# A change to a kernel

A Trainium2 kernel in raw Bass. Each change is traced through the code before it is run; then its result is given, and at the end why.

## The inputs

From the reference program:

~~~python
D_MODEL = 1024
BATCH = 1
SEQ = 1024
DEPTH = 2
GRID_W = 64
HEAD_DIM = D_MODEL // 16
GROUP_W = 4 * HEAD_DIM
MIX_WIDTH = 4 * GROUP_W
N_HEADS_A = 4
N_KV_A = 2
GQA_GROUP = N_HEADS_A // N_KV_A
N_HEADS_B = 4
MLA_Q_RANK = 3 * HEAD_DIM
MLA_KV_RANK = 2 * HEAD_DIM
MLA_NOPE = HEAD_DIM
MLA_ROPE = HEAD_DIM // 2
MLA_V = HEAD_DIM
N_HEADS_C = 4
DIFF_QK = HEAD_DIM // 2
DIFF_V = HEAD_DIM
N_HEADS_D = 4
NA_ROWS_MAX = 8
NA_COLS = 16
D_FF = 4 * D_MODEL
Q_BLOCK = 128
ROPE_BASE = 10000.0
EPS = 1e-6
A_COLS = (N_HEADS_A + 2 * N_KV_A) * HEAD_DIM
B_COLS = MLA_Q_RANK + MLA_KV_RANK + MLA_ROPE
C_COLS = 3 * GROUP_W
D_COLS = 3 * GROUP_W
IN_COLS = A_COLS + B_COLS + C_COLS + D_COLS
SPLITS = (A_COLS, A_COLS + B_COLS, A_COLS + B_COLS + C_COLS)
kernel_name = 'hybrid_parallel_heads_encoder'
_drawn_inputs = setup_inputs
def setup_inputs(seed: int = 0) -> dict:
    key = jax.random.key(seed)
    ks = jax.random.split(key, 26)
    L = DEPTH
    def dense(k, fan_in, fan_out):
        return jax.random.normal(k, (L, fan_in, fan_out), jnp.float32) * fan_in ** -0.5
    def gain(k, dim):
        return 1.0 + 0.02 * jax.random.normal(k, (L, dim), jnp.float32)
    def small(k, shape, sc):
        return sc * jax.random.normal(k, shape, jnp.float32)
    return {
        'x': jax.random.normal(ks[0], (BATCH, SEQ, D_MODEL), jnp.float32),
        'norm_mix_pre': gain(ks[1], D_MODEL),
        'norm_mix_post': gain(ks[2], D_MODEL),
        'norm_mlp_pre': gain(ks[3], D_MODEL),
        'norm_mlp_post': gain(ks[4], D_MODEL),
        'w_in': dense(ks[5], D_MODEL, IN_COLS),
        'a_q_norm': gain(ks[6], HEAD_DIM),
        'a_k_norm': gain(ks[7], HEAD_DIM),
        'b_cq_norm': gain(ks[8], MLA_Q_RANK),
        'b_ckv_norm': gain(ks[9], MLA_KV_RANK),
        'b_w_uq': dense(ks[10], MLA_Q_RANK, N_HEADS_B * (MLA_NOPE + MLA_ROPE)),
        'b_w_ukv': dense(ks[11], MLA_KV_RANK, N_HEADS_B * (MLA_NOPE + MLA_V)),
        'c_lambda_q1': small(ks[12], (L, DIFF_QK), 0.1),
        'c_lambda_k1': small(ks[13], (L, DIFF_QK), 0.1),
        'c_lambda_q2': small(ks[14], (L, DIFF_QK), 0.1),
        'c_lambda_k2': small(ks[15], (L, DIFF_QK), 0.1),
        'd_rel_bias': small(ks[16], (L, N_HEADS_D, 2 * NA_ROWS_MAX - 1, 2 * NA_COLS - 1), 0.1),
        'g_out_a': gain(ks[17], GROUP_W),
        'g_out_b': gain(ks[18], GROUP_W),
        'g_out_c': gain(ks[19], DIFF_V),
        'g_out_d': gain(ks[20], GROUP_W),
        'w_out': dense(ks[21], MIX_WIDTH, D_MODEL),
        'w_up': dense(ks[22], D_MODEL, D_FF),
        'w_down': dense(ks[23], D_FF, D_MODEL),
    }
def setup_inputs(seed=0):
    import zlib
    import numpy as np
    out = dict(_drawn_inputs(seed))
    spreads = {}
    factors = {'norm_mix_post': 2.98,
     'norm_mlp_pre': 3.546,
     'norm_mlp_post': 3.646,
     'a_q_norm': 7.639,
     'a_k_norm': 7.103,
     'b_cq_norm': 8.0,
     'b_ckv_norm': 3.879,
     'c_lambda_q2': 3.657,
     'c_lambda_k2': 2.975,
     'g_out_a': 5.992,
     'g_out_b': 6.314,
     'g_out_c': 8.0,
     'g_out_d': 6.119}
    for name, (base, spread) in spreads.items():
        noise = np.random.default_rng([zlib.crc32(name.encode()), seed]).standard_normal(out[name].shape)
        drawn = base * np.exp(spread * noise) if base else spread * noise
        out[name] = __import__('jax').numpy.asarray(drawn.astype(out[name].dtype))
    for name, factor in factors.items():
        out[name] = (out[name] * factor).astype(out[name].dtype)
    return out
~~~

## The kernel

This version passes the check below. Parts that the changes do not touch are left out, as marked.

~~~python
from contextlib import ExitStack
import itertools
import math
import numpy as np
import concourse.bass as bass
from concourse import mybir
ALU = mybir.AluOpType
ACT = mybir.ActivationFunctionType
AX_X = mybir.AxisListType.X
F32 = mybir.dt.float32
F32R = mybir.dt.float32r
P = 128
SEQ, D, DEPTH = 1024, 1024, 2
NT = SEQ // P
KT = D // P
HALF = 512
HD = 64
GRID_W = 64
NHEAD = 4
B_Q, B_KV, B_ROPE = 3 * HD, 2 * HD, HD // 2
# ... lines 21 to 25 left out
NA_R, NA_C = 8, 16
REL_C = 2 * NA_C - 1
REL_R = 2 * NA_R - 1
# ... lines 29 to 32 left out
REL_PAD = 256
REL_ROW = REL_N + 2 * REL_PAD
GRID_H = SEQ // GRID_W
STRIP = P // GRID_H
# ... lines 37 to 95 left out
def build(nc, a, out):
    with ExitStack() as ctx:
        S = Sems(ctx, nc)
# ... lines 99 to 112 left out
        h_hi = sb(ctx, "h_hi", [P, KT, SEQ], F32R)
# ... lines 114 to 165 left out
        def front_stage(w, vec, wa_h, wa_l, opening):
            TURN_LAG, VALUE_LAG = 2, 4
            N_ALL = NHEAD * NT
# ... lines 169 to 171 left out
            with ExitStack() as c, nc.Block() as block:
# ... lines 173 to 192 left out
                nmax = cm.take("nmax_c", [P, 2 * N_ALL])
                z = cm.take("z_c", [P, 2, N_ALL])
                rz = cm.take("rz_c", [P, 2, N_ALL])
                weight = cm.take("weight_c", [P, N_ALL])
# ... lines 197 to 206 left out
                vt = arena((80, 88)).take("v_out", [P, 2, 2 * NHEAD, P], F32R)
                a_raw = [arena(span).take(f"a_row_raw{j}", [P, A_FIRST // 2, HALF]) for j, span in enumerate(((28, 34), (36, 42)))]
                u_ps = ps(c, "u_ps_p", [P, 4, HALF])
                t_ps = ps(c, "t_ps_p", [P, 4, HALF])
# ... lines 211 to 220 left out
                def x_turned(t):
                    return pair_of_banks(t_ps, 2 * (t % 2))
                def unit_out(u):
                    return pair_of_banks(u_ps, 2 * u) if u < 2 else pair_of_banks(t_ps, 0)
                def unit_scale(u):
                    return 1.0 if u % 2 else c_scale[:, u // 2:u // 2 + 1] if u < 4 else -HD ** -0.5
                def s_ps(r):
                    return pair_of_banks(u_ps, 2 * r)
# ... lines 229 to 235 stand in the diff
                    return (slice(None), n // 2 % 2, slice(b * NT // 2, (b + 1) * NT // 2),
                            slice(n % 2 * P, (n % 2 + 1) * P))
# ... lines 238 to 253 stand in the diff
                    return a_raw[r // 3][:, r % 3, :]
                @block.sync
                def _(sp):
# ... lines 257 to 275 left out
                    def spill_fill(i):
                        sp.wait_ge(S["fill_lo"], i + 1)
                        spill_half(LEAD + i // 2, i % 2)
# ... lines 279 to 362 left out
                    spill_fill(0)
                    unit(6)
                    spill_fill(1)
                    spill_fill(2)
# ... lines 367 to 382 stand in the diff
                        sp.wait_ge(S[f"spilled{j}"], 32 * UNITS)
                    for j in range(2):
                        sp.wait_ge(S[f"c_spilled{j}"], 16 * NHEAD // 2)
# ... lines 386 to 435 left out
                def _(pe):
# ... lines 437 to 469 left out
                    for i in range(4 if opening else 2, NT):
                        if i >= 4:
                            pe.wait_ge(S["row_taken"], i - 3)
                        for k in range(KT):
                            row_product(i, k)
                    for u in range(LEAD):
                        pe.wait_ge(S["w_lo"], u + 1)
                        if u < 2:
                            pe.wait_ge(S["row_taken"], NT - 2 + 2 * u)
                        for k in range(KT):
                            last = part_products(unit_out(u), u_h[u % 3][:, k, :], u_l[u % 3][:, k, :], h_hi[:, k, :],
                                                 h_lo[:, k, :], k == 0, k == KT - 1)
                        last.then_inc(S["gemm_done"], 1)
                    def fill(i, lo, hi):
# ... lines 484 to 491 stand in the diff
                            last = nc.tensor.matmul(fill_ps(i), wt[u % 3][:, k, :], x_[:, k, half(i)], start=(at == 0),
                                                    stop=(at == 3 * KT - 1))
                        if hi == 3 * KT:
                            last.then_inc(S["fill_done"], 1)
                    def scores(n, r):
# ... lines 497 to 499 left out
                        else:
                            pe.wait_ge(S["exp_done"], 2 * n + r - 1)
                        if t == 0 and r == 0:
                            pe.wait_ge(S[f"head_landed{h % 2}"], 16 * 9 * (h // 2 + 1))
                        for at in (0, HALF):
                            last = nc.tensor.matmul(s_ps(r)[:, at:at + HALF], ops[h % 2]["q_s"][:, r, tokens(t)],
                                                    ops[h % 2]["k_s"][:, r, at:at + HALF], start=True, stop=True)
                        last.then_inc(S["scores_done"], 1)
                    def turn(n, b):
# ... lines 509 to 514 left out
                        transposes(pe, t_ps[:, b, :], lambda k: first[:, n % 3, (4 * b + k) * P:(4 * b + k + 1) * P], 4) \
                            .then_inc(S["ptr_done"], 1)
                    def values(g, part):
                        if part == 0:
                            pe.wait_ge(S["pt_lo"], 4 * g + 4)
                            if g == 0:
                                pe.wait_ge(S["fill_lo"], 2)
# ... lines 522 to 555 left out
                def _(act):
                    def row_high(r):
# ... lines 558 to 561 left out
                        nc.scalar.activation(wv_h[:, r, :], row_source(r), ACT.Copy).then_inc(S["row_hi"], 1)
                    def a_row_high(r):
# ... lines 564 to 568 left out
                        nc.scalar.activation(wa_h[:, r, :], a_source(r), ACT.Copy).then_inc(S["row_hi"], 1)
# ... lines 570 to 576 left out
                    def unit_weight_high(u):
# ... lines 578 to 582 left out
                        nc.scalar.activation(u_h[u % 3][:, :, :], u_raw[:, :, :], ACT.Copy).then_inc(S["w_hi"], 1)
                    def unit_high(u):
# ... lines 585 to 593 left out
                        nc.scalar.activation(st_h[:, :], unit_out(u), ACT.Copy, scale=unit_scale(u)).then_inc(S["hi_done"], 1)
                    def fill_high(i):
                        u = LEAD + i // 2
                        act.wait_ge(S["fill_done"], i + 1)
                        act.wait_ge(S[f"spilled{i % 2}"], 32 * u)
                        nc.scalar.activation(st_h[:, half(i)], fill_ps(i), ACT.Copy, scale=unit_scale(u)) \
                            .then_inc(S["fill_hi"], 1)
# ... lines 601 to 608 left out
                    def h_high(t):
                        act.wait_ge(S["x_turned"], t + 1)
                        nc.scalar.activation(h_hi[:, :, tokens(t)], by_feature(x_turned(t)),
                                             ACT.Copy).then_inc(S["h_hi_done"], 1)
# ... lines 613 to 633 left out
                    def exponential(n, r):
# ... lines 635 to 641 left out
                        nc.scalar.activation(dst, s_ps(r), ACT.Exp, scale=-1.0, bias=nmax[:, e:e + 1],
                                             accum_out=z[:, r, n:n + 1]).then_inc(S["exp_done"], 1)
                    def scale_sum(n):
                        if n == 0:
                            act.wait_ge(S["lam_done"], 1)
                        act.wait_ge(S["exp_done"], 2 * n + 1)
                        nc.scalar.activation(weight[:, n:n + 1], z[:, 0, n:n + 1], ACT.Copy, scale=lam) \
                            .then_inc(S["lam_scaled"], 1)
                    def high(n, b):
# ... lines 651 to 653 left out
                        nc.scalar.activation(pt_h[place(n, b)], turned(b), ACT.Copy).then_inc(S["pt_hi"], 1)
                    def lift(g):
# ... lines 656 to 658 left out
                        nc.scalar.activation(ot[:, :], ot_ps, ACT.Copy).then_inc(S["ot_done"], 1)
# ... lines 660 to 674 left out
                    unit_high(0)
                    unit_weight_high(3)
                    unit_high(1)
# ... lines 678 to 690 stand in the diff
                            exponential(n + 1, 0)
                        if 0 <= n - TURN_LAG < N_ALL:
                            high(n - TURN_LAG, 1)
                        if n + 1 < N_ALL:
# ... lines 695 to 701 left out
                        if n == N_ALL + 1:
                            a_row_high(0)
                        if n == N_ALL + 2:
# ... lines 705 to 707 left out
                def _(dve):
# ... lines 709 to 713 left out
                    def value_low(t):
                        dve.wait_ge(S["v_hi"], t + 1)
                        nc.vector.tensor_tensor(vt[:, t % 2, :, HD:P], u_ps[:, t % 4, :].rearrange("p (h d) -> p h d", d=HD),
                                                vt[:, t % 2, :, 0:HD], ALU.subtract).then_inc(S["v_lo"], 1)
                        dve.wait_ge(S["v_lo"], t + 1)
                        dve.sem_inc(S["row_taken"], 1)
# ... lines 720 to 724 left out
                    def unit_low(u):
                        dve.wait_ge(S["hi_done"], u + 1)
                        low_part(st_l[:, :], unit_out(u), st_h[:, :], u).then_inc(S["lo_done"], 1)
                    def fill_low(i):
                        dve.wait_ge(S["fill_hi"], i + 1)
                        low_part(st_l[:, half(i)], fill_ps(i), st_h[:, half(i)], LEAD + i // 2).then_inc(S["fill_lo"], 1)
# ... lines 731 to 765 left out
                    def weigh(n):
                        dve.wait_ge(S["exp_done"], 2 * n + 2)
# ... lines 768 to 790 left out
                    dve.wait_ge(S["lam_exp"], 1)
                    after(nc.vector.tensor_tensor(lam, ls[:, 1:2], ls[:, 0:1], ALU.subtract))
                    after(nc.vector.tensor_tensor(lam, lam, li[:, 0:1], ALU.subtract))
# ... lines 794 to 807 stand in the diff
                            maximum(n + 1, 1)
                        s = n - VALUE_LAG
                        if s >= 1 and s % 2 == 0:
                            divide(s // 2 - 1)
                        if 0 <= n - TURN_LAG < N_ALL:
# ... lines 813 to 815 left out
        def rows_stage(w, vec, wq, wkv, A, B, w1_h, w1_l):
# ... lines 817 to 820 left out
            with ExitStack() as c, nc.Block() as block:
                bw = arena((64, 80))
                bw_h = bw.take("bh_w_h", [P, 3, NHEAD, P], F32R)
                bw_l = bw.take("bh_w_l", [P, 3, NHEAD, P], F32R)
# ... lines 825 to 831 left out
                at = arena((104, 128))
                gc_q = at.take("cos_q", [P, NT, HD])
                gs_q = at.take("sin_q", [P, NT, HD])
                gc_k = at.take("cos_k", [P, NT, HD])
                gs_k = at.take("sin_k", [P, NT, HD])
                sq = at.take("a_sq", [P, 2, 6 * HD])
                xn = at.take("a_xn", [P, 6, HD])
                t1 = at.take("a_t1", [P, 6, HD])
                t2 = at.take("a_t2", [P, 6, HD])
                res = at.take("a_res", [P, 2, 6, 2, HD])
                g_a = at.take("a_gain", [P, 2, HD])
                ss = at.take("a_ss", [P, 2, 6])
                row_raw = arena((128, 132)).take("w_row_raw", [P, 2, HALF])
                bw_raw = arena((128, 134)).take("bh_w_raw", [P, 3, NHEAD, P])
# ... lines 846 to 864 left out
                u_ps = ps(c, "u_ps_p", [P, 4, HALF])
                t_ps = ps(c, "t_ps_p", [P, 2, SEQ])
# ... lines 867 to 872 left out
                    return r // KT, r % KT
                def row_source(q):
# ... lines 875 to 880 stand in the diff
                    return unit_out(g).rearrange("p (t e d) -> p t e d", t=4, e=NHEAD)
                @block.sync
                def _(sp):
# ... lines 884 to 902 left out
                    for k, rows in enumerate(w_rows[0:2]):
                        q_rows = wq[k * P:k * P + rows]
                        nope = bw_raw[0:rows, k, 0:2, :].rearrange("p u (h d) -> p (u h) d", h=2)
                        rope = bw_raw[0:rows, k, 2, :].rearrange("p (e d) -> p e d", e=NHEAD)
                        swap = bw_raw[0:rows, k, 3, :].rearrange("p (e d) -> p e d", e=NHEAD)
# ... lines 908 to 934 left out
                    sp.wait_ge(S["stack_landed"], 16 * (2 + 2 * NHEAD))
# ... lines 936 to 953 left out
                def _(pe):
                    def row_product(i, k):
                        hi, lo = row_dst[i // NT]
                        n = row_width[i // NT]
                        for x, wt in ((h_hi, hi), (h_hi, lo), (h_lo, hi)):
                            last = nc.tensor.matmul(u_ps[:, i % 4, 0:n], x[:, k, tokens(i)], wt[:, k, :],
                                                    start=(k == 0 and x is h_hi and wt is hi),
                                                    stop=(k == KT - 1 and x is h_lo))
                        if k == KT - 1:
                            last.then_inc(S["row_done"], 1)
                    def turn_back(j):
                        if j >= 2:
                            pe.wait_ge(S["back_lo"], j - 1)
                        if j < NT:
                            pe.wait_ge(S["res_done"], j + 1)
                            transposes(pe, t_ps[:, j % 2, :], lambda h: res[:, j % 2, h].rearrange("p a d -> p (a d)"), 6) \
                                .then_inc(S["back_done"], 1)
                        else:
                            pe.wait_ge(S["b_res"], j - NT + 1)
                            transposes(pe, t_ps[:, j % 2, :], lambda k: xb[:, j % 2, k * P:(k + 1) * P], 3) \
                                .then_inc(S["back_done"], 1)
# ... lines 975 to 979 left out
                    for i in range(2, 2 * NT):
                        if i == NT:
                            pe.wait_ge(S["row_lo"], N_ROWS)
                        if i >= 4:
                            pe.wait_ge(S["row_taken"], i - 3)
# ... lines 985 to 1003 stand in the diff
                            last = part_products(dst, bw_h[0:rows, k, j, :], bw_l[0:rows, k, j, :],
                                                 b_h[0:rows, k, :], b_l[0:rows, k, :], k == 0, k == 1)
                        return last
                    def key_unit(j, dst):
                        return part_products(dst, bw_h[:, 2, j, :], bw_l[:, 2, j, :], b_h[:, 2, :], b_l[:, 2, :], True, True)
                    def value_tiles(g, dst):
                        wv_h, wv_l = (x[:, 2, 2:4, :].rearrange("p u d -> p (u d)") for x in (bw_h, bw_l))
                        for i in range(4):
                            out_cols = dst[:, i * 2 * P:(i + 1) * 2 * P]
                            for x, wt in ((b_h, wv_h), (b_h, wv_l), (b_l, wv_h)):
                                last = nc.tensor.matmul(out_cols, x[:, 2, tokens(4 * g + i)], wt,
                                                        start=(x is b_h and wt is wv_h), stop=(x is b_l))
# ... lines 1016 to 1033 stand in the diff
                        part, k = row_of(q)
                        act.wait_ge(S[f"row_landed{q % 2}"], 16 * (q // 2 + 1))
                        nc.scalar.activation(row_dst[part][0][:, k, :], row_source(q), ACT.Copy).then_inc(S["row_hi"], 1)
                    def a_square(t):
# ... lines 1038 to 1040 left out
                        nc.scalar.activation(sq[:, t % 2, :], u_ps[:, t % 4, 0:6 * HD], ACT.Square) \
                            .then_inc(S["square_done"], 1)
                        nc.scalar.activation(A["v_s"][:, :, t, 0:HD],
                                             u_ps[:, t % 4, 6 * HD:NA].rearrange("p (k d) -> p k d", k=2), ACT.Copy) \
# ... lines 1045 to 1048 left out
                    def back_high(j):
                        act.wait_ge(S["back_done"], j + 1)
                        if j < NT:
                            nc.scalar.activation(A["q_h"][:, :, tokens(j)],
                                                 t_ps[:, j % 2, 0:HALF].rearrange("p (h n) -> p h n", h=4),
                                                 ACT.Copy, scale=HD ** -0.5)
                            nc.scalar.activation(A["k_s"][:, :, tokens(j)],
                                                 t_ps[:, j % 2, HALF:6 * P].rearrange("p (h n) -> p h n", h=2),
                                                 ACT.Copy).then_inc(S["back_hi"], 1)
                        else:
                            nc.scalar.activation(b_h[:, :, tokens(j)],
                                                 t_ps[:, j % 2, 0:3 * P].rearrange("p (h n) -> p h n", h=3),
                                                 ACT.Copy).then_inc(S["back_hi"], 1)
                    def b_square(t):
                        act.wait_ge(S["row_done"], NT + t + 1)
                        x = u_ps[:, t % 4, :]
# ... lines 1065 to 1070 left out
                    def b_weights_high():
                        act.wait_ge(S["copy_landed"], 16 * 10)
                        for k, rows in enumerate(w_rows):
                            nc.scalar.activation(bw_h[0:rows, k, :, :], bw_raw[0:rows, k, :, :], ACT.Copy) \
                                .then_inc(S["bw_hi"], 1)
                    def rope_high():
                        act.wait_ge(S["rope_done"], 1)
                        nc.scalar.activation(rope_h[:, :], roped[:, :], ACT.Copy).then_inc(S["rope_hi"], 1)
                    def query_high(e):
                        act.wait_ge(S["q_gemm"], e // 2 + 1)
                        nc.scalar.activation(B["q_h"][0:HD, e, :], t_ps[e % 2 * HD:(e % 2 + 1) * HD, e // 2, :], ACT.Copy,
# ... lines 1082 to 1088 stand in the diff
                        nc.scalar.activation(head_values(g)[:, :, :, 0:HD], value_products(g), ACT.Copy) \
                            .then_inc(S["tt_hi"], 1)
                    row_high(0)
# ... lines 1092 to 1101 left out
                    for t in range(NT):
# ... lines 1103 to 1105 left out
                            b_weights_high()
                        if t == 3:
                            act.wait_ge(S["w_landed"], 16)
# ... lines 1109 to 1114 stand in the diff
                    head_values_high(1)
# ... lines 1116 to 1123 stand in the diff
                    def after(ins):
                        step[0] += 1
                        ins.then_inc(S["dve_step"], 1)
# ... lines 1127 to 1141 left out
                    def a_sums(t):
                        dve.wait_ge(S["square_done"], t + 1)
                        if t >= 2:
                            dve.wait_ge(S["row_taken"], t - 1)
                        nc.vector.tensor_reduce(ss[:, t % 2, :], sq[:, t % 2, :].rearrange("p (h d) -> p h d", d=HD),
                                                AX_X, ALU.add).then_inc(S["sum_done"], 1)
                    def a_norm(t):
                        dve.wait_ge(S["a_v_hi"], t + 1)
                        nc.vector.tensor_tensor(A["v_s"][:, :, t, HD:P],
                                                u_ps[:, t % 4, 6 * HD:NA].rearrange("p (k d) -> p k d", k=2),
# ... lines 1152 to 1154 left out
                        nc.vector.tensor_tensor(xn[:, :, :], u_ps[:, t % 4, 0:6 * HD].rearrange("p (h d) -> p h d", d=HD),
                                                ss[:, t % 2, :].unsqueeze(2).to_broadcast([P, 6, HD]), ALU.mult) \
                            .then_inc(S["row_taken"], 1)
                        dve.wait_ge(S["row_taken"], t + 1)
# ... lines 1159 to 1174 left out
                    def back_low(j):
                        dve.wait_ge(S["back_hi"], j + 1)
                        if j < NT:
                            nc.vector.scalar_tensor_tensor(out=A["q_l"][:, :, tokens(j)],
                                                           in0=t_ps[:, j % 2, 0:HALF].rearrange("p (h n) -> p h n", h=4),
                                                           scalar=HD ** -0.5, in1=A["q_h"][:, :, tokens(j)],
                                                           op0=ALU.mult, op1=ALU.subtract)
                            nc.vector.tensor_tensor(A["k_s"][HD:P, :, tokens(j)],
                                                    t_ps[HD:P, j % 2, HALF:6 * P].rearrange("p (h n) -> p h n", h=2),
                                                    A["k_s"][HD:P, :, tokens(j)], ALU.subtract).then_inc(S["back_lo"], 1)
                        else:
                            nc.vector.tensor_tensor(b_l[:, :, tokens(j)],
                                                    t_ps[:, j % 2, 0:3 * P].rearrange("p (h n) -> p h n", h=3),
                                                    b_h[:, :, tokens(j)], ALU.subtract).then_inc(S["back_lo"], 1)
                    def b_norm(t):
                        x = u_ps[:, t % 4, :]
                        k0 = B_Q + B_KV
# ... lines 1192 to 1197 left out
                        nc.vector.scalar_tensor_tensor(out=xb[:, t % 2, 2 * P:3 * P], in0=x[:, B_Q:k0],
                                                       scalar=b_st[:, 1, t:t + 1], in1=g_b[:, B_Q:k0],
                                                       op0=ALU.mult, op1=ALU.mult)
                        counted(nc.vector.tensor_tensor(b_t1[:, :], x[:, k0:k0 + B_ROPE], cos_b[:, t, :], ALU.mult))
                        counted(nc.vector.tensor_tensor(b_t2[:, 0:half], x[:, k0 + half:k0 + B_ROPE], sin_b[:, t, 0:half],
                                                        ALU.mult))
                        counted(nc.vector.tensor_tensor(b_t2[:, half:B_ROPE], x[:, k0:k0 + half],
                                                        sin_b[:, t, half:B_ROPE], ALU.mult))
                        dve.wait_ge(S["dve_step"], step[0])
                        dve.sem_inc(S["row_taken"], 1)
                        nc.vector.tensor_tensor(xb[:, t % 2, B_Q:B_Q + B_ROPE], b_t1[:, :], b_t2[:, :], ALU.add) \
# ... lines 1209 to 1215 stand in the diff
                                                             in1=cs[:, 1, :], op0=ALU.mult, op1=ALU.mult))
                        nc.vector.tensor_tensor(roped[:, :], roped[:, :], t_ps[:, 1, :], ALU.add) \
                            .then_inc(S["rope_done"], 1)
# ... lines 1219 to 1222 left out
                    def query_low(e):
                        dve.wait_ge(S["q_hi"], e + 1)
                        nc.vector.scalar_tensor_tensor(out=B["q_l"][0:HD, e, :],
                                                       in0=t_ps[e % 2 * HD:(e % 2 + 1) * HD, e // 2, :], scalar=QK ** -0.5,
                                                       in1=B["q_h"][0:HD, e, :], op0=ALU.mult, op1=ALU.subtract) \
# ... lines 1228 to 1234 stand in the diff
                        nc.vector.tensor_tensor(head_values(g)[:, :, :, HD:P], value_products(g),
                                                head_values(g)[:, :, :, 0:HD], ALU.subtract).then_inc(S["tt_lo"], 1)
                    tables()
# ... lines 1238 to 1243 left out
                    dve.wait_ge(S["gain_landed"], 16 * 4)
                    for t in range(NT):
                        b_norm(t)
# ... lines 1247 to 1252 stand in the diff
                    head_values_low(0)
                    rope_low()
# ... lines 1255 to 1262 stand in the diff
            n_groups = n_all // 2
            kmax = max(t[1] for t in tiles)
            base_of = [min(tiles[i][0], tiles[i + 1][0]) for i in range(0, NT, 2)]
# ... lines 1266 to 1273 left out
            with ExitStack() as c, nc.Block() as block:
# ... lines 1275 to 1281 left out
                t_ps = ps(c, f"t_ps_{tag}", [P, 2, HALF])
                ot_ps = ps(c, f"ot_ps_{tag}", [P, HALF])
                o_ps = ps(c, f"o_ps_{tag}", [P, NT, HD])
                if fetch is not None:
# ... lines 1286 to 1289 left out
                def _(pool):
                    clear_last(pool)
                    if pool_work is not None:
# ... lines 1293 to 1304 left out
                def _(pe):
                    def scores(n):
                        m, i = seq(n)
                        first, cnt = tiles[i][0:2]
                        if n >= 2:
                            pe.wait_ge(S["exp_done"], n - 1)
# ... lines 1311 to 1318 left out
                    def turn(n):
                        m, i = seq(n)
                        pe.wait_ge(S["exp_done"], n + 1)
# ... lines 1322 to 1367 left out
                def _(act):
                    def split(n):
# ... lines 1370 to 1374 left out
                        for p, k0, k1 in pieces(n):
                            act.wait_ge(S["ptr_done"], p + 1)
                            nc.scalar.activation(pt_h[:, g % 2, off + k0:off + k1, j * P:(j + 1) * P],
                                                 turned(p, k0, k1),
                                                 ACT.Copy).then_inc(S["pt_hi"], 1)
# ... lines 1380 to 1385 left out
                    def exponential(n):
# ... lines 1387 to 1390 left out
                        nc.scalar.activation(prob[:, n % 2, 0:cnt * P], s_ps[:, n % 2, 0:cnt * P], ACT.Exp,
                                             scale=1.0 if tiles[n % NT][2] is None else -1.0, bias=nmax[:, n:n + 1], accum_out=z[:, n:n + 1]) \
                            .then_inc(S["exp_done"], 1)
# ... lines 1394 to 1402 left out
                def _(dve):
# ... lines 1404 to 1420 left out
                    def split(n):
# ... lines 1422 to 1424 left out
                        for p, k0, k1 in pieces(n):
                            dve.wait_ge(S["pt_hi"], p + 1)
                            at = (slice(None), g % 2, slice(off + k0, off + k1), slice(j * P, (j + 1) * P))
# ... lines 1428 to 1446 left out
        def window_stage(mem, maps, tiles, mix_cols, mix, fetch, values_landed):
# ... lines 1448 to 1459 left out
            with ExitStack() as c, nc.Block() as block:
# ... lines 1461 to 1467 left out
                t_ps = ps(c, "t_ps_d", [P, 2, HALF])
# ... lines 1469 to 1484 left out
                def _(pe):
                    def scores(n):
                        m, i = n // NT, n % NT
                        first, cnt = tiles[i][0:2]
                        if n >= DEEP:
                            pe.wait_ge(S["exp_done"], n - DEEP + 1)
# ... lines 1491 to 1495 left out
                    def turn(n):
                        pe.wait_ge(S["exp_done"], n + 1)
# ... lines 1498 to 1541 left out
                def _(act):
                    def exponential(n):
# ... lines 1544 to 1547 left out
                        nc.scalar.activation(prob[:, n % DEEP, 0:cnt * P], s_ps[:, n % DEEP, 0:cnt * P], ACT.Exp,
                                             scale=-1.0, bias=nmax[:, n:n + 1], accum_out=z[:, n:n + 1]) \
                            .then_inc(S["exp_done"], 1)
                    def high(n):
# ... lines 1552 to 1555 left out
                        nc.scalar.activation(pt_h[place(n)], turned(n), ACT.Copy).then_inc(S["pt_hi"], 1)
# ... lines 1557 to 1607 left out
        for layer in range(DEPTH):
# ... lines 1609 to 1616 left out
            B = {"q_h": h_hi[:, 0:NHEAD, :], "k_h": h_hi[:, NHEAD:2 * NHEAD, :],
# ... lines 1618 to 1696 left out
            def fetch_biases(sp):
# ... lines 1698 to 1700 left out
                for h in range(NHEAD):
                    for s in range(3):
                        at = REL_PAD + h * REL_R * REL_C + (NA_R - 1) * REL_C + NA_C - 1 + (s - 1) * STRIP
# ... lines 1704 to 1707 left out
            def fetch_ab(sp):
# ... lines 1709 to 1713 left out
                sp.wait_ge(S["c_landed"], 16 * NHEAD)
            def mask_bias(pool):
                pool.wait_ge(S["const_landed"], 16)
                pool.wait_ge(S["bias_landed"], 16 * 3 * NHEAD)
# ... lines 1718 to 1770 left out
            with ExitStack() as c, nc.Block() as block:
# ... lines 1772 to 1819 left out
                def _(pe):
                    def turn_mix(t):
                        pe.wait_ge(S["norm_done"], t + 1)
                        if t >= 1:
                            pe.wait_ge(S["tt_lo"], t)
# ... lines 1825 to 1843 left out
                    pe.wait_ge(S["tt_lo"], 1)
# ... lines 1845 to 1853 left out
                    for t in range(1, NT):
                        pe.wait_ge(S["tt_lo"], t + 1)
# ... lines 1856 to 1866 left out
                def _(act):
# ... lines 1868 to 1874 left out
                    def mix_high(t):
                        act.wait_ge(S["tt_done"], t + 1)
                        nc.scalar.activation(h_hi[:, :, t * P:(t + 1) * P], by_feature(m_ps),
                                             ACT.Copy).then_inc(S["tt_hi"], 1)
# ... lines 1879 to 1895 left out
                    def high(s):
                        ks = slice(0, KT) if s < NT // 2 else HIGH
                        act.wait_ge(S["tr_done"], s + 1)
                        nc.scalar.activation(h_f[:, ks, s * P:(s + 1) * P], by_feature(h_ps)[:, ks, :],
                                             ACT.Copy).then_inc(S["hi_done"], 1)
# ... lines 1901 to 1927 left out
                def _(dve):
# ... lines 1929 to 1955 left out
                    def mix_low(t):
                        dve.wait_ge(S["tt_hi"], t + 1)
                        nc.vector.tensor_tensor(h_lo[:, :, t * P:(t + 1) * P], by_feature(m_ps),
                                                h_hi[:, :, t * P:(t + 1) * P], ALU.subtract) \
                            .then_inc(S["tt_lo"], 1)
# ... lines 1961 to 2028 left out
            with ExitStack() as c, nc.Block() as block:
                RING = 8
                NG = NPAIR // 2
                N_ALL = 7 * NG
# ... lines 2033 to 2106 left out
                def _(sp):
# ... lines 2108 to 2128 left out
                    def residual(t):
# ... lines 2130 to 2133 left out
                        if t == HT + 2:
                            sp.wait_ge(S["d_lo"], N_ALL - 2)
# ... lines 2136 to 2168 left out
                    sp.wait_ge(S["d_lo"], N_ALL)
# ... lines 2170 to 2252 left out
                def _(act):
                    def tok_block_high(j):
                        src, _, ks, tok = tok_blocks[j]
                        nc.scalar.activation(hc_h[:, j], src[:, ks, tok], ACT.Copy).then_inc(S["hc_hi"], 1)
                    def weight_high(x):
# ... lines 2258 to 2264 left out
                        nc.scalar.activation(w_h[:, x % RING], weight_block(x), ACT.Copy).then_inc(S["w_hi"], 1)
                    def copy_product(m, j, dst, sem):
# ... lines 2267 to 2269 left out
                        nc.scalar.activation(dst, bank(m, bank_of[j]), ACT.Copy).then_inc(S[sem], 1)
# ... lines 2271 to 2275 left out
                    def high(n):
# ... lines 2277 to 2281 left out
                        nc.scalar.activation(g_h[:, n % 4], dn_raw[:, n % 3], ACT.Copy).then_inc(S["d_hi"], 1)
# ... lines 2283 to 2343 left out
                    def tok_high(s):
# ... lines 2345 to 2347 left out
                        nc.scalar.activation(h_hi[:, :, s * P:(s + 1) * P], by_feature(turned(s)),
                                             ACT.Copy).then_inc(S["hi_done"], 1)
# ... lines 2350 to 2586 left out
~~~

## The check

Each version is built for the chip and then run in the instruction-level simulator with its race detector on. The run must end, and the outputs must be finite and agree with the reference within bounds. A version can fail by a data race, a semaphore race, a deadlock, NaN or inf, wrong values, a read of memory that it has not written, or a refusal by the build. The simulator fills memory that was never written with NaN and refuses most reads of bytes that still belong to an earlier tile.

## Change 1, to the kernel above

~~~diff
--- before.py
+++ after.py
@@ -229,7 +229,8 @@
                 ot_ps = t_ps[:, 2, 0:2 * P]
                 o_ps = t_ps[:, 2, 2 * P:2 * P + 2 * HD].rearrange("p (t d) -> p t d", t=2)
                 def fill_ps(i):
-                    return t_ps[:, 2 if i == 1 else 3, :]
+                    return t_ps[:, 2, :] if i == 1 else u_ps[:, i - 6, :] if i >= 6 else t_ps[:, 3, :]
+                FILL_AFTER = {2: 1, 3: 3, 4: 4, 5: 5}
                 def turned(b):
                     return t_ps[:, b, :].rearrange("p (k n) -> p k n", k=NT // 2)
                 def place(n, b):
@@ -238,16 +239,15 @@
                 def half(i):
                     return slice(i % 2 * HALF, (i % 2 + 1) * HALF)
                 def fill_part(n):
-                    if n < 2:
-                        return 2, 12 * n, 12 * n + 12
-                    if 4 <= n < 28 and (n - 4) % 6 < 5:
-                        at = (n - 4) % 6
-                        return (n - 4) // 6 + 3, 5 * at, min(5 * at + 5, 3 * KT)
-                    if n in (32, 33):
-                        return 7, 12 * (n - 32), 12 * (n - 31)
+                    if n in (0, 33, 34):
+                        return 2 if n == 0 else n - 27, 0, 3 * KT
+                    if n in (2, 3, 31, 32):
+                        at = 12 * (n % 2) if n < 4 else 12 * (n - 31)
+                        return 3 if n < 4 else 5, at, at + 12
+                    if 6 <= n < 30 and n % 2 == 0:
+                        return 4, n - 6, n - 4
                     return None
-                def fill_taken(n):
-                    return n if n in (1, 2) else (n - 9) // 6 + 3 if 4 <= n < 28 and n % 6 == 3 else 7 if n == 34 else None
+                FILLS_TAKEN = {1: (1, 2), 4: (3,), 29: (4,), 33: (5,), 34: (6,), 35: (7,)}
                 def row_source(r):
                     return rows_first[:, r, :] if r < ROWS_FIRST else v_raw[:, r % 2, :]
                 def a_source(r):
@@ -367,16 +367,16 @@
                     spill_fill(3)
                     load_head(2)
                     spill_mix(0)
-                    spill_fill(4)
                     load_head(3)
                     spill_mix(1)
-                    spill_fill(5)
-                    spill_fill(6)
                     spill_mix(2)
+                    spill_fill(4)
                     sp.wait_ge(S["max_done"], 2 * N_ALL)
                     sp.wait_ge(S["fill_done"], 4)
                     for r in range(A_FIRST):
                         sp.dma_start(a_source(r), w[r * P:(r + 1) * P, A0:A0 + 8 * HD]).then_inc(S[f"a_row_landed{r // 2}"], 16)
+                    spill_fill(5)
+                    spill_fill(6)
                     spill_fill(7)
                     spill_mix(3)
                     for j in range(2):
@@ -484,8 +484,10 @@
                         u = LEAD + i // 2
                         if lo == 0:
                             pe.wait_ge(S["w_lo"], u + 1)
-                            if i >= 2:
-                                pe.wait_ge(S["fill_lo"], 1 if i == 2 else i)
+                            if i in FILL_AFTER:
+                                pe.wait_ge(S["fill_lo"], FILL_AFTER[i])
+                            if i >= 6:
+                                pe.wait_ge(S["exp_done"], 2 * N_ALL)
                         for at in range(lo, hi):
                             k, j = at // 3, at % 3
                             wt, x_ = ((u_h, h_hi), (u_h, h_lo), (u_l, h_hi))[j]
@@ -678,13 +680,13 @@
                     unit_weight_high(4)
                     unit_high(2)
                     unit_weight_high(5)
+                    fill_high(0)
                     exponential(0, 0)
                     exponential(0, 1)
                     scale_sum(0)
-                    fill_high(0)
                     for n in range(N_ALL + VALUE_LAG):
-                        if fill_taken(n) is not None:
-                            fill_high(fill_taken(n))
+                        for i in FILLS_TAKEN.get(n, ()):
+                            fill_high(i)
                         if 0 <= n - TURN_LAG < N_ALL:
                             high(n - TURN_LAG, 0)
                         if n + 1 < N_ALL:
@@ -794,14 +796,14 @@
                     dve.sem_inc(S["lam_done"], 1)
                     for u in range(LEAD):
                         unit_low(u)
+                    fill_low(0)
                     maximum(0, 0)
                     maximum(0, 1)
-                    fill_low(0)
                     for n in range(N_ALL + VALUE_LAG + 1):
                         if n + 1 < N_ALL:
                             maximum(n + 1, 0)
-                        if fill_taken(n) is not None:
-                            fill_low(fill_taken(n))
+                        for i in FILLS_TAKEN.get(n, ()):
+                            fill_low(i)
                         if n < N_ALL:
                             weigh(n)
                         if n + 1 < N_ALL:
@@ -875,6 +877,8 @@
                     return row_raw[:, q % 2, 0:row_width[row_of(q)[0]]]
                 def unit_out(u):
                     return u_ps[:, 2 * (u % 2):2 * (u % 2) + 2, :].rearrange("p a n -> p (a n)")
+                def key_bank(j):
+                    return unit_out(1) if j == 0 else t_ps[:, 0, :]
                 def head_values(g):
                     return B["v_s"][:, :, 4 * g:4 * g + 4, :].rearrange("p e t d -> p t e d")
                 def value_products(g):
@@ -985,19 +989,19 @@
                         for k in range(KT):
                             row_product(i, k)
                         turn_back(i - 2)
-                    def unit_half(j):
+                    def unit_half(j, k0, k1):
                         o, tok = u_ps[:, j, :], slice(j * HALF, (j + 1) * HALF)
-                        for k in range(KT):
+                        for k in range(k0, k1):
                             for wt, x in ((u_h, h_hi), (u_h, h_lo), (u_l, h_hi)):
                                 last = nc.tensor.matmul(o, wt[:, k, :], x[:, k, tok], start=(k == 0 and x is h_hi and wt is u_h),
                                                         stop=(k == KT - 1 and wt is u_l))
                         return last
                     pe.wait_ge(S["w_lo"], 1)
                     pe.wait_ge(S["row_taken"], 2 * NT - 2)
-                    unit_half(0)
+                    unit_half(0, 0, KT)
                     turn_back(2 * NT - 2)
-                    unit_half(1).then_inc(S["unit_done"], 1)
                     turn_back(2 * NT - 1)
+                    unit_half(1, 0, 3)
                     def query_unit(j, dst):
                         for k in range(2):
                             rows = w_rows[k]
@@ -1016,18 +1020,19 @@
                         return last
                     pe.wait_ge(S["bw_lo"], 3)
                     pe.wait_ge(S["back_lo"], 2 * NT)
-                    query_unit(2, t_ps[:, 0, :])
+                    pe.wait_ge(S["row_taken"], 2 * NT)
+                    for j in range(2):
+                        key_unit(j, key_bank(j)).then_inc(S["kv_gemm"], 1)
+                    unit_half(1, 3, KT).then_inc(S["unit_done"], 1)
                     query_unit(3, t_ps[:, 1, :]).then_inc(S["rope_gemm"], 1)
-                    pe.wait_ge(S["row_taken"], 2 * NT)
+                    pe.wait_ge(S["k_lo"], NHEAD)
+                    query_unit(2, t_ps[:, 0, :]).then_inc(S["rope_gemm"], 1)
                     pe.wait_ge(S["unit_lo"], 1)
                     for g in range(2):
                         value_tiles(g, unit_out(g)).then_inc(S["tt_done"], 1)
                     pe.wait_ge(S["rope_done"], 1)
                     for j in range(2):
                         query_unit(j, t_ps[:, j, :]).then_inc(S["q_gemm"], 1)
-                    for j in range(2):
-                        pe.wait_ge(S["tt_lo"], j + 1)
-                        key_unit(j, unit_out(j)).then_inc(S["kv_gemm"], 1)
                 @block.scalar
                 def _(act):
                     def row_high(q):
@@ -1082,7 +1087,7 @@
                                              scale=QK ** -0.5).then_inc(S["q_hi"], 1)
                     def key_high(e):
                         act.wait_ge(S["kv_gemm"], e // 2 + 1)
-                        nc.scalar.activation(B["k_h"][0:HD, e, :], unit_out(e // 2)[e % 2 * HD:(e % 2 + 1) * HD], ACT.Copy) \
+                        nc.scalar.activation(B["k_h"][0:HD, e, :], key_bank(e // 2)[e % 2 * HD:(e % 2 + 1) * HD], ACT.Copy) \
                             .then_inc(S["k_hi"], 1)
                     def head_values_high(g):
                         act.wait_ge(S["tt_done"], g + 1)
@@ -1109,6 +1114,8 @@
                             nc.scalar.activation(u_h[:, :, :], u_raw[:, :, :], ACT.Copy).then_inc(S["w_hi"], 1)
                     back_high(2 * NT - 2)
                     back_high(2 * NT - 1)
+                    for e in range(NHEAD):
+                        key_high(e)
                     act.wait_ge(S["unit_done"], 1)
                     nc.scalar.activation(st_h[:, :], unit_out(0), ACT.Copy).then_inc(S["unit_hi"], 1)
                     head_values_high(0)
@@ -1116,8 +1123,6 @@
                     rope_high()
                     for e in range(NHEAD):
                         query_high(e)
-                    for e in range(NHEAD):
-                        key_high(e)
                 @block.vector
                 def _(dve):
                     step = [0]
@@ -1209,7 +1214,7 @@
                             .then_inc(S["b_res"], 1)
                     def rope():
                         dve.wait_ge(S["table_landed"], 16 * 2 * NHEAD)
-                        dve.wait_ge(S["rope_gemm"], 1)
+                        dve.wait_ge(S["rope_gemm"], 2)
                         counted(nc.vector.scalar_tensor_tensor(out=roped[:, :], in0=t_ps[:, 0, :], scalar=QK ** -0.5,
                                                                in1=cs[:, 0, :], op0=ALU.mult, op1=ALU.mult))
                         after(nc.vector.scalar_tensor_tensor(out=t_ps[:, 1, :], in0=t_ps[:, 1, :], scalar=QK ** -0.5,
@@ -1228,7 +1233,7 @@
                             .then_inc(S["q_lo"], 1)
                     def key_low(e):
                         dve.wait_ge(S["k_hi"], e + 1)
-                        nc.vector.tensor_tensor(B["k_l"][0:HD, e, :], unit_out(e // 2)[e % 2 * HD:(e % 2 + 1) * HD],
+                        nc.vector.tensor_tensor(B["k_l"][0:HD, e, :], key_bank(e // 2)[e % 2 * HD:(e % 2 + 1) * HD],
                                                 B["k_h"][0:HD, e, :], ALU.subtract).then_inc(S["k_lo"], 1)
                     def head_values_low(g):
                         dve.wait_ge(S["tt_hi"], g + 1)
@@ -1247,6 +1252,8 @@
                         back_low(NT + t - 2)
                     back_low(2 * NT - 2)
                     back_low(2 * NT - 1)
+                    for e in range(NHEAD):
+                        key_low(e)
                     dve.wait_ge(S["unit_hi"], 1)
                     nc.vector.tensor_tensor(st_l[:, :], unit_out(0), st_h[:, :], ALU.subtract).then_inc(S["unit_lo"], 1)
                     rope()
@@ -1255,8 +1262,6 @@
                     head_values_low(1)
                     for e in range(NHEAD):
                         query_low(e)
-                    for e in range(NHEAD):
-                        key_low(e)
             end_stage()
         def attention_stage(tag, mem, prob_mem, maps, tiles, mix_cols, mix, fetch=None, values_landed=0, pool_work=None):
             n_all = len(maps) * NT
~~~

### Trace

1. The hunks in order.
 - `fill_ps`, `FILL_AFTER`: fills 6 and 7 move from bank 3 of `t_ps` to banks 0 and 1 of `u_ps`.
 - `fill_part`, `FILLS_TAKEN`: a new timetable for fills 2 to 7.
 - Sync queue: `spill_fill(4)` to `(6)` go later, around the `a_source` loads.
 - `fill`: waits come from `FILL_AFTER`, and fills 6 and 7 wait on `exp_done`.
 - Scalar and vector queues: fill 0 goes before the first exponential and maximum, and the loops use `FILLS_TAKEN`.
 - `key_bank`: key unit 0 in banks 2 and 3 of `u_ps`, key unit 1 in `t_ps[:, 0]`.
 - `unit_half` is split by k; half 1 runs k 0..2, then the key units, then k 3..7.
 - `query_unit(3)` now precedes `query_unit(2)`, each incrementing `rope_gemm`; `query_unit(2)` waits `k_lo`.
 - `key_high` and `key_low` move ahead of the unit's evacuation; `rope` waits `rope_gemm` 2.

2. Fill coverage. `spill_fill(0)`, `unit(6)` and `u = LEAD + i // 2` agree with LEAD 3 and fills 0..7 for units 3..6. KT is 8, so each fill has 24 products. Fill 2 runs all 24 at n=0; fill 3 has 0..11 at n=2 and 12..23 at n=3. Fill 4 has pairs at n=6, 8, ..., 28, the last being (22, 24). Fill 5 has 0..11 at n=31 and 12..23 at n=32. Fills 6 and 7 run whole at n=33 and n=34. Each reaches `hi == 3 * KT` once, in order, so `fill_done` counts correctly.

3. Is a bank of a fill still being read when the next fill starts? Fill 2 follows fill 0 in bank 3 and waits `fill_lo` 1. Fill 3 waits 3, fill 4 waits 4, fill 5 waits 5, so each predecessor has been subtracted. Fills 6 and 7 take `u_ps` banks 0 and 1, the home of `s_ps(0)`. They wait `exp_done` 64, so every exponential has completed, and each exponential uses `bias=nmax[...]`, which the maximum must have supplied. These banks are clear of scores.

4. Can the new timetable deadlock? `fill_high(1)` and `fill_high(2)` at n=1 need `spilled1` 96 and `spilled0` 128; the latter is met by `spill_fill(0)`, which needs only `fill_lo` 1. Fill 3 then needs `fill_lo` 3, given by the vector queue at n=1. At n=29 fill 4 is taken. `fill_high(6)` at n=34 needs `spilled0` 192, hence `spill_fill(4)`, which follows `spill_mix(2)`; head 2's last group 11 is divided at s=24, n=28. `fill_high(7)` needs `spill_fill(5)`, after `max_done` 64, which the vector queue reaches at n=30. No cycle appears. The tensor queue's opening order and the memory beneath `a_raw` are left out, so the earlier `fill_high(0)` and the earlier loads cannot be fully settled.

5. Rows stage, PSUM. Is key unit 0 safe in banks 2 and 3 of `u_ps`? Rows 14 and 15 use them, and `pe.wait_ge(S["row_taken"], 2 * NT)` precedes `key_unit`. Key unit 1 in `t_ps[:, 0]` follows `back_lo` 16. `query_unit(2)` reuses that bank after `k_lo` 4, and `value_tiles(1)` reuses banks 2 and 3 after the same wait. These close.

6. Does interrupting the accumulation of half 1 lose its partial sum? It lives in bank 1 of `u_ps`. The intervening starts are in banks 2 and 3 of `u_ps` and in `t_ps`. The Trainium skill (PSUM) says a first matmul clears written bits only in its own bank and quadrants, so k 3..7 still add onto k 0..2.

7. Does the earlier `key_high` write anything that is still needed? It is
 `nc.scalar.activation(B["k_h"][0:HD, e, :], key_bank(e // 2)[...], ACT.Copy)`.
 The layer loop defines `B = {"q_h": h_hi[:, 0:NHEAD, :], "k_h": h_hi[:, NHEAD:2 * NHEAD, :],`. NHEAD is 4, so `key_high(e)` writes `h_hi[0:64, 4 + e, 0:1024]`. That is the only `h_hi` printed, the [P, KT, SEQ] buffer taken in `build`.

8. Who reads those bytes? `unit_half(1, 3, KT)` computes `nc.tensor.matmul(o, wt[:, k, :], x[:, k, tok], ...)` for k=3..7, with x being `h_hi` twice per k and tok 512..1023. At k=4 it reads `h_hi[0:128, 4, 512:1024]`, which contains half of what `key_high(0)` writes; k=5, 6, 7 meet heads 1, 2, 3.

9. Is there an order between them? The tensor queue is `key_unit(0)` with `kv_gemm` to 1, `key_unit(1)` with `kv_gemm` to 2, then `unit_half(1, 3, KT).then_inc(S["unit_done"], 1)`. The scalar queue runs `key_high(0)` after `back_high(2 * NT - 1)` with only `act.wait_ge(S["kv_gemm"], e // 2 + 1)`. `kv_gemm` 1 is posted before the remaining products of half 1 are issued. The scalar wait on `unit_done` comes after all four `key_high` calls.
 Could an earlier scalar wait cover it? No: `unit_done` is raised only behind these reads, and `back_high` waits on earlier turns.
 Could the tensor queue wait for the write instead? Its `k_lo` wait comes after `unit_half(1, 3, KT)`. Neither direction is ordered, and the engines run independently.

10. Why was this safe before? `key_unit` came last, after `tt_lo` and `unit_lo`, so `unit_done` had passed before any write to `B["k_h"]`. The move removed that order. `B["k_l"]` has its definition left out, so a second clash of the same kind through `key_low` cannot be settled.

11. Remaining counts: `rope_gemm` now gets two increments and `rope` waits 2; `query_unit(0)` and `(1)` still wait `rope_done`. `key_low` precedes `unit_lo` on the vector queue and needs only `k_hi`, so the `k_lo` 4 wait is met.

12. Weighing. The front stage shows no fault in its printed lines. In the rows stage, scalar writes of `B["k_h"]` into `h_hi` chunks 4..7 are unordered with tensor reads of the same partitions and tokens 512..1023. That is a write against a read in SBUF in both layers, whatever the timing. Wrong values could follow, but the race detector should meet the unordered pair first. Forecast: a data race on `h_hi`.

Verdict before the run: it fails with a data race (chance of passing: 4 in 100).

### Result

The version failed with a data race.

~~~text
RaceCondition: Single-core race (core 0)
WRITE(h_hi) without proper synchronization with prior op READ(h_hi) which is PE instruction #1771, but this WRITE is only synchronized with PE instructions through #1759.
Prior Instruction I-3876 :  PE Matmult out=[dt.float32@u_ps_p2_set+512:[[2048, 128], [1, 512]]] in=[dt.float32r@h_hi_set+4608:[[8192, 128], [1, 512]], dt.float32r@w_l7_3216_set+512:[[1024, 128], [1, 128]]] start_tensor_calc=False stop_tensor_calc=False tile_size=(128, 128) tile_position=(0, 0) 
Current Instruction I-4124 : ACT Activation wait:S[event1_23]>=1 out=[dt.float32r@h_hi_set+4096:[[8192, 64], [1, 1024]]] in=[dt.float32@u_ps_p2_set+1024:[[2048, 64], [1, 1024]], 0, 1, 0] func=ActivationFunctionType.Copy  update:S[event1_37]++1
~~~

## Trying a fix

Steps 7 to 9 found it: READ `h_hi_set+4608` in #1771 is chunk 4, tokens 512 onward, of `unit_half(1, 3, KT)`; WRITE `+4096` is `key_high(0)`, synchronized through #1759 only. Chunks 4 to 7 must be read before the key units; likely also for `k_l`.

~~~diff
--- before.py
+++ after.py
@@ -992,8 +992,9 @@
                     def unit_half(j, k0, k1):
                         o, tok = u_ps[:, j, :], slice(j * HALF, (j + 1) * HALF)
-                        for k in range(k0, k1):
+                        for i in range(k0, k1):
+                            k = (i + NHEAD) % KT
                             for wt, x in ((u_h, h_hi), (u_h, h_lo), (u_l, h_hi)):
-                                last = nc.tensor.matmul(o, wt[:, k, :], x[:, k, tok], start=(k == 0 and x is h_hi and wt is u_h),
-                                                        stop=(k == KT - 1 and wt is u_l))
+                                last = nc.tensor.matmul(o, wt[:, k, :], x[:, k, tok], start=(i == 0 and x is h_hi and wt is u_h),
+                                                        stop=(i == KT - 1 and wt is u_l))
                         return last
                     pe.wait_ge(S["w_lo"], 1)
@@ -1002,5 +1003,5 @@
                     turn_back(2 * NT - 2)
                     turn_back(2 * NT - 1)
-                    unit_half(1, 0, 3)
+                    unit_half(1, 0, NHEAD)
                     def query_unit(j, dst):
                         for k in range(2):
@@ -1024,5 +1025,5 @@
                     for j in range(2):
                         key_unit(j, key_bank(j)).then_inc(S["kv_gemm"], 1)
-                    unit_half(1, 3, KT).then_inc(S["unit_done"], 1)
+                    unit_half(1, NHEAD, KT).then_inc(S["unit_done"], 1)
                     query_unit(3, t_ps[:, 1, :]).then_inc(S["rope_gemm"], 1)
                     pe.wait_ge(S["k_lo"], NHEAD)
~~~

Both halves now take chunks 4 to 7 first, so every read of the bytes of `B["k_h"]` precedes `kv_gemm`, and the products left after the key units read chunks 0 to 3 only. The start flag follows the new first product. No semaphore count changes. The risk is the left-out `B["k_l"]`: likely `h_lo` chunks 4 to 7, which the same order clears; a different placement could race. A fault hidden behind this one also remains possible. Chance of passing: 80 in 100.

The patched version passed the check.

The run confirms that the patch cures the fault in the simulator; it was not run on a chip. It keeps the interruption, but after the key units 12 products of half 1 remain instead of 15. "Must be read before" is too strong: a scalar wait for `unit_done` before `key_high(0)` would also order the pair. The remark on `k_l` guesses at left-out lines; the pass does not prove it.

## Why change 1 failed

Engines are ordered only by semaphores, and unsynchronised access to the same memory is a real hazard; the Trainium skill (Architecture) states this. The Trainium skill (TensorE) also states that matmuls complete in program order, so `kv_gemm` covers whatever the tensor queue ran earlier. Before the change the whole of half 1 ran ahead of `key_unit`, and that order protected these lines. A chip is exposed to wrong products as well; not run.

The trace in hindsight. Steps 7 to 9 decided it.

Step 9 is false in "posted before the remaining products of half 1 are issued". The increment comes when the last matmul of `key_unit(0)` completes, and later products may already be queued. What holds is that `kv_gemm` 1 does not cover their completion.

Step 5's "that bank" is two banks: `t_ps` is `[P, 2, SEQ]` there, so `t_ps[:, 0, :]` holds 1024 fp32 per partition; its ordering holds all the same. Step 2's LEAD of 3 is inferred, its definition being left out. Step 4's `spill_mix` dependence, opening order and `a_raw` memory, and step 10's `B["k_l"]`, also rest on left-out lines.

The patched version keeps the front-stage edits, so step 4's doubts close for the simulator. It puts the products of chunks 4 to 7 of half 1 ahead of the key units, and so ahead of `key_low`, and those of chunks 0 to 3 behind the key units. The pass reports no race with those later reads; whether the failing version had a second clash through `B["k_l"]` stays open.

To carry over. When a producer's matmuls are moved ahead of other work on the tensor queue, check what its consumer overwrites through aliases such as `B["k_h"]` in `h_hi`, and that every matmul still reading those bytes either precedes the one whose semaphore releases the consumer or is covered by another wait that the consumer makes before it writes.
